# A change to a kernel

A Trainium2 kernel in Tile. Each change is traced through the code before it is run; then its result is given, and at the end why.

## The inputs

From the reference program:

~~~python
D_MODEL = 1024
BATCH = 1
SEQ = 256
DEPTH = 2
EPS = 1e-6
HEAD_DIM = 64
ATTN_Q_HEADS = 8
ATTN_KV_HEADS = 2
ATTN_GROUP = ATTN_Q_HEADS // ATTN_KV_HEADS
ATTN_WIDTH = ATTN_Q_HEADS * HEAD_DIM
KV_WIDTH = ATTN_KV_HEADS * HEAD_DIM
WINDOW = 128
ATTN_BLOCK = WINDOW
ROPE_THETA = 10000.0
SSM_HEADS = 8
SSM_HEAD_DIM = 64
SSM_WIDTH = SSM_HEADS * SSM_HEAD_DIM
SSM_GROUPS = 2
SSM_HEADS_PER_GROUP = SSM_HEADS // SSM_GROUPS
SSM_STATE = 128
CONV_WIDTH = 4
CONV_CH = SSM_WIDTH + 2 * SSM_GROUPS * SSM_STATE
CHUNK = 128
MIX_WIDTH = ATTN_WIDTH + SSM_WIDTH
IN_WIDTH = ATTN_WIDTH + 2 * KV_WIDTH + SSM_WIDTH + CONV_CH + SSM_HEADS
IN_SPLITS = [ATTN_WIDTH,
             ATTN_WIDTH + KV_WIDTH,
             ATTN_WIDTH + 2 * KV_WIDTH,
             ATTN_WIDTH + 2 * KV_WIDTH + SSM_WIDTH,
             ATTN_WIDTH + 2 * KV_WIDTH + SSM_WIDTH + CONV_CH]
FFN_DIM = 2816
N_EXPERTS = 8
TOP_K = 2
EXPERT_DIM = 3584
MOE_BLOCK = 256
N_DENSE = (DEPTH + 1) // 2
~~~

The reference program's inputs, by name, type and shape:

~~~text
x: float32 [1, 256, 1024]
c: float32 [1, 1024]
positions: int32 [1, 256]
ada_w: float32 [2, 1024, 6144]
ada_b: float32 [2, 6144]
norm_mix_g: float32 [2, 1024]
norm_ffn_g: float32 [2, 1024]
w_in: float32 [2, 1024, 2312]
w_out: float32 [2, 1024, 1024]
attn_sinks: float32 [2, 8]
conv_w: float32 [2, 4, 1024]
conv_b: float32 [2, 1024]
dt_bias: float32 [2, 8]
a_log: float32 [2, 8]
d_skip: float32 [2, 8]
ssm_norm_g: float32 [2, 512]
ffn_w_gate: float32 [1, 1024, 2816]
ffn_w_up: float32 [1, 1024, 2816]
ffn_w_down: float32 [1, 2816, 1024]
router_w: float32 [1, 1024, 8]
moe_w_gate: float32 [1, 8, 1024, 3584]
moe_w_up: float32 [1, 8, 1024, 3584]
moe_w_down: float32 [1, 8, 3584, 1024]
final_norm_g: float32 [1024]
~~~

## The kernel

This version passes the check below. Parts that the changes do not touch are left out, as marked.

~~~python
import numpy as np
from contextlib import ExitStack
import concourse.bass as bass
import concourse.tile as tile
from concourse import mybir
F32 = mybir.dt.float32
F32R = mybir.dt.float32r
I32 = mybir.dt.int32
U32 = mybir.dt.uint32
AF = mybir.ActivationFunctionType
OP = mybir.AluOpType
AX = mybir.AxisListType
P = 128
D = 1024
KT = D // P
T = 256
DEPTH = 2
EPS = 1e-6
IN_W = 2312
FFN = 2816
NE = 8
ED = 3584
CAP = P
NEG = -1.0e30
RAW = 2080
RAW_BUFS = 8
SPLIT_BUFS = 5
LOOK = 2
DT_Y = 2
# ... lines 30 to 38 stand in the diff
    left = 2.0 * np.pi
    parts = []
    for bits in (9, 11, 11):
        e = np.floor(np.log2(left))
        q = 2.0 ** (e - bits + 1)
        v = np.floor(left / q) * q
        parts.append(float(v))
        left -= v
    parts.append(float(np.float32(left)))
    return parts
class Weight:
    def __init__(self, parts, nk, width):
        self.parts, self.half, self.width = parts, nk // 2, width
    def _at(self, which, k):
        t = self.parts[k // self.half][which]
        o = (k % self.half) * self.width
        return t[:, o:o + self.width]
    def hi(self, k, a=0, b=None):
# ... lines 57 to 59 left out
class Stream:
    def __init__(self, nc, raw_pool, split_pool, units):
        self.nc, self.raw_pool, self.split_pool, self.units = nc, raw_pool, split_pool, units
        self.loaded = 0
        self.held = 0
        self.spare = []
        self.borrowed = {}
        self.tiles = {}
        self.parts = {}
        self.next = 0
        self.split_to = 0
        self.split_unit = None
        self.split_half = 0
        self.split_count = 0
        self.used_count = 0
    def pump(self):
        while self.loaded < len(self.units):
# ... lines 77 to 88 left out
    def load(self, j, parts):
        base = 0
        loads = self.units[j]["loads"]
        if callable(loads):
            loads = loads()
        for t in parts:
# ... lines 95 to 110 left out
        self.tiles[j] = parts
    def lend(self, limit, parts):
        self.spare.append((limit, parts))
        self.pump()
# ... lines 115 to 122 left out
    def _split(self):
        if self.split_unit is None:
            j = self.split_to
            while j < len(self.units) and self.units[j]["kind"] != "w":
                j += 1
            if j not in self.tiles:
                return False
            self.split_unit, self.split_half = j, 0
            self.parts[j] = []
        nc, j = self.nc, self.split_unit
        h = self.units[j]["n"] // 2
        a = h * self.split_half
        hi = self.split_pool.tile([P, RAW // 2], F32R, name="hi")
        lo = self.split_pool.tile([P, RAW // 2], F32R, name="lo")
        for o, t in self.view(j, a, a + h):
            w = t.shape[-1]
            self.last_hi = nc.scalar.activation(hi[:, o:o + w], t, AF.Copy).ins
            self.last_lo = nc.vector.tensor_tensor(lo[:, o:o + w], t, hi[:, o:o + w].bitcast(F32), op=OP.subtract).ins
        self.parts[j].append((hi, lo))
        self.split_half += 1
        self.split_count += 1
        if self.split_half == 2:
# ... lines 145 to 152 stand in the diff
        u = self.units[j]
        assert u["kind"] == "w" and u["tag"] == tag, (u["tag"], tag)
        self.next += 1
        while j not in self.parts or len(self.parts[j]) < 2:
            assert self._split()
        return Weight(self.parts.pop(j), nk, u["n"] // nk)
    def used(self):
        self.used_count += 1
        self.prime()
    def take_m(self, tag):
        j = self.next
        u = self.units[j]
        assert u["kind"] == "m" and u["tag"] == tag and j in self.tiles, (u["tag"], tag)
        self.next += 1
        return j
# ... lines 168 to 174 left out
    def take_raw(self, tag):
        j = self.next
        u = self.units[j]
        assert u["kind"] == "raw" and u["tag"] == tag, (u["tag"], tag)
        self.next += 1
        return j, self.tiles[j][0]
    def release(self, j):
        if j in self.borrowed:
            self.spare.append(self.borrowed.pop(j))
# ... lines 184 to 186 left out
def trunk(ctx, tc, x, c, positions, ada_w, ada_b, norm_mix_g, norm_ffn_g, w_in, w_out, attn_sinks,
          conv_w, conv_b, dt_bias, a_log, d_skip, ssm_norm_g, ffn_w_gate, ffn_w_up, ffn_w_down,
          router_w, moe_w_gate, moe_w_up, moe_w_down, final_norm_g, inv_freq, out, dbg=None):
    nc = tc.nc
    V, A, G, PE = nc.vector, nc.scalar, nc.gpsimd, nc.tensor
    const = ctx.enter_context(tc.tile_pool(name="const", bufs=1))
    raw_pool = ctx.enter_context(tc.tile_pool(name="raws", bufs=RAW_BUFS))
    split_pool = ctx.enter_context(tc.tile_pool(name="splits", bufs=SPLIT_BUFS))
    act = ctx.enter_context(tc.tile_pool(name="act", bufs=1))
    psum = ctx.enter_context(tc.tile_pool(name="psum", bufs=1, space=bass.MemoryType.PSUM))
    def ps(tag):
        return psum.tile([P, 512], F32, name="ps_" + tag, tag=tag, bufs={"w": 3, "m": 3, "d": 1, "a": 1}[tag])
    def bcast_rows(src, n, off=0):
        return bass.AP(tensor=src.tensor, offset=src.offset + off, ap=[[0, P], [1, n]])
    units = []
    def add_w(tag, loads, n):
        units.append(dict(kind="w", tag=tag, loads=loads, n=n))
    def add_cols(tag, w2d, c0, width):
        for kh in range(2):
            src = w2d[kh * 512:(kh + 1) * 512, c0:c0 + width].rearrange("(k p) f -> p k f", p=P)
            add_w(tag, [(0, 4 * width, src)], 4 * width)
    def add_rows(tag, w2d, r0, nrow):
        src = w2d[r0:r0 + nrow * P, :].rearrange("(k p) f -> p k f", p=P)
        add_w(tag, [(0, nrow * D, src)], nrow * D)
    def add_ada(l, g, k):
        units.append(dict(kind="raw", tag=("ada", l, g, k), n=2048,
# ... lines 213 to 216 left out
    def win_units(l):
        out_ = []
        for tag, c0, width in WIN:
            if width == 256:
                src = w_in[l, :, c0:c0 + width].rearrange("(k p) f -> p k f", p=P)
                out_.append(lambda s=src, t=tag: add_w((t, l), [(0, 8 * 256, s)], 8 * 256))
            else:
                for kh in range(2):
                    src = w_in[l, kh * 512:(kh + 1) * 512, c0:c0 + width].rearrange("(k p) f -> p k f", p=P)
                    out_.append(lambda s=src, t=tag, w=width: add_w((t, l), [(0, 4 * w, s)], 4 * w))
        return out_
    def ffn_units():
        out_ = []
        def add_d(r0):
            src = ffn_w_down[0, r0:r0 + 256, :].rearrange("(k p) f -> p k f", p=P)
            out_.append(lambda s=src: add_w(("d", "ffn"), [(0, 2048, s)], 2048))
        for c0 in range(0, FFN, 256):
            for wt, tag in ((ffn_w_gate[0], "g"), (ffn_w_up[0], "u")):
                src = wt[:, c0:c0 + 256].rearrange("(k p) f -> p k f", p=P)
                out_.append(lambda s=src, t=tag: add_w((t, "ffn"), [(0, 2048, s)], 2048))
            if c0:
                add_d(c0 - 256)
        add_d(FFN - 256)
        return out_
    def add_ada_half(l, part, k2):
        src = ada_w[l, k2 * 2 * P:(k2 + 1) * 2 * P, 4096 + part * D:4096 + (part + 1) * D].rearrange("(k p) f -> p k f", p=P)
        units.append(dict(kind="raw", tag=("adah", l, part, k2), n=2048, loads=[(0, 2048, src)]))
# ... lines 244 to 247 left out
    def add_first(half, k2):
        rows = ada_w[0, k2 * 2 * P:(k2 + 1) * 2 * P, :]
        units.append(dict(kind="raw", tag=("first", half, k2), n=2048, loads=[
            (i * D, (i + 1) * D, rows[:, i * D + half * 512:i * D + half * 512 + 512].rearrange("(k p) f -> p k f", p=P))
# ... lines 252 to 257 left out
    for i, j in enumerate(FIRST):
        win0[j]()
        for k2 in FIRST_FILL.get(i, ()):
            add_first(1, k2)
        for _ in range(FILL[i]):
# ... lines 263 to 273 left out
    for i, f in enumerate(ffn_units()):
        f()
        for _ in range(ada_at[i]):
# ... lines 277 to 284 left out
    kinds = "HLHLHLHL"
    expert_at = {0: 0}
    half = P // 2
    chunks = [(c0, min(1024, ED - c0)) for c0 in range(0, ED, 1024)]
    LAST = len(chunks) - 1
    def add_m(tag, w4d, p, r0, rows, c0, width):
        def loads():
            e = expert_at[p]
            if isinstance(e, int):
                src = w4d[0, e, r0:r0 + rows, c0:c0 + width].rearrange("(k p) f -> p k f", p=P)
            else:
                src = w4d[0, bass.ds(e, 1), r0:r0 + rows, c0:c0 + width].rearrange("e (k p) f -> p (e k) f", p=P)
            return [(0, 2048, src)]
        units.append(dict(kind="w" if kinds[p] == "H" else "m", tag=(tag, p), loads=loads, n=2048))
    def add_down(p, ch):
# ... lines 300 to 316 stand in the diff
    G.iota(jp, pattern=[[1, P]], base=0, channel_multiplier=-1, allow_small_or_imprecise_dtypes=True)
    iota_t = const.tile([P, T], F32)
    G.iota(iota_t, pattern=[[1, T]], base=1, channel_multiplier=0, allow_small_or_imprecise_dtypes=True)
    ident = const.tile([P, P], F32)
    V.tensor_scalar(ident, jp, 0.0, None, op0=OP.is_equal)
    rank_at = const.tile([P, NE], F32)
    G.iota(rank_at, pattern=[[1, NE // 2], [NE // 2, 2]], base=0, channel_multiplier=0, allow_small_or_imprecise_dtypes=True)
    pick8 = const.tile([P, NE], F32)
    V.tensor_reduce(pick8, ident.rearrange("p (i c) -> p c i", i=4)[:, 0:NE, :], axis=AX.X, op=OP.add)
    tri = const.tile([P, P], F32)
    V.tensor_scalar(tri, jp, 0.0, None, op0=OP.is_ge)
    BF = mybir.dt.bfloat16
    before = const.tile([P, P], BF)
    V.tensor_scalar(before, jp, 0.0, None, op0=OP.is_gt)
    masks = act.tile([P, 2, 2 * T], BF, name="masks", tag="masks")
# ... lines 332 to 352 left out
    crow = act.tile([P, D], F32, name="crow", tag="misc")[0:8, 0:P]
    nc.scalar.dma_start(crow, bass.AP(tensor=c.tensor, offset=c.offset, ap=[[P, 8], [1, P]]))
    xtok = act.tile([P, 2, D], F32, name="xtok", tag="A8")
# ... lines 356 to 368 left out
    V.scalar_tensor_tensor(ct, cth, 1.0, ct, op0=OP.add, op1=OP.mult)
    total = act.tile([P, 2], F32, name="total", tag="ftot")
    for b in range(2):
        junk = act.tile([P, D], F32, name="junk", tag="adar")
        started = A.activation(junk, xtok[:, b, :], AF.Square, accum_out=total[:, b:b + 1])
    with tc.issue_after(started.ins):
# ... lines 375 to 382 left out
        for i, t in enumerate((attn_sinks, dt_bias, a_log, d_skip)):
# ... lines 384 to 411 left out
        V.tensor_scalar(half, half, 0.5, None, op0=OP.mult)
# ... lines 413 to 415 left out
    def angles():
# ... lines 417 to 419 left out
        tmp = act.tile([P, 8, 2, 32], F32, name="tmp", tag="rm", bufs=2)
# ... lines 421 to 444 left out
    def first_step(half, k2):
# ... lines 446 to 449 left out
        for k in range(2):
            for i in range(2):
                q = k * 2 + i
                PE.matmul(p[32 * q:32 * q + 32, :], ct[:, k2 * 2 + k:k2 * 2 + k + 1].to_broadcast([P, 32]),
                          t[:, i * D + k * 512:i * D + (k + 1) * 512], start=(k2 == 0), stop=(k2 == 3))
        S.release(j)
        if k2 == 3:
            ada_ps[1] = act.tile([P, D], F32, name="adar", tag="adar")[:, 0:512]
# ... lines 458 to 469 left out
    def ada_late(l, g, k):
        j, t = S.take_raw(("ada", l, g, k))
        if k == 0:
            ada_acc[g] = act.tile([P, 2048], F32, name="adacc", tag=("A8", "B8", "xbc")[g])
# ... lines 474 to 482 left out
    def half_late(l, part, k2):
        j, t = S.take_raw(("adah", l, part, k2))
        if k2 == 0:
            ada_acc[3] = act.tile([P, D], F32, name="adacc", tag="cx")
        acc = ada_acc[3]
        for k in range(2):
            kk = k2 * 2 + k
            tk = t[:, k * D:(k + 1) * D]
# ... lines 491 to 496 left out
        if k2 == 3:
# ... lines 498 to 500 left out
            r = act.tile([P, D], F32, name="adar", tag="adar")
# ... lines 502 to 509 left out
    def ada_out(l, g, p):
        r = act.tile([P, D], F32, name="adar", tag="adar")[:, 0:512]
# ... lines 512 to 518 left out
    def ada_half(l, part, k2):
# ... lines 520 to 523 left out
        for k in range(2):
            kk = k2 * 2 + k
            for i in range(2):
                q = k * 2 + i
                PE.matmul(p[32 * q:32 * q + 32, :], ct[:, kk:kk + 1].to_broadcast([P, 32]),
                          t[:, k * D + i * 512:k * D + (i + 1) * 512], start=(k2 == 0), stop=(k2 == 3))
        S.release(j)
        if k2 == 3:
            r = act.tile([P, D], F32, name="adar", tag="adar")[:, 0:512]
# ... lines 533 to 543 left out
    def rsqrt(ss, scale, n, tag):
# ... lines 545 to 554 left out
        for _ in range(3):
# ... lines 556 to 560 left out
    class Norm:
        def __init__(self, total=None):
            self.p, self.total = None, total
        def add(self, k):
            if self.p is None:
# ... lines 566 to 570 left out
        def rstd(self):
            if self.total is not None:
                return rsqrt(self.total, 1.0 / D, 2, "n")
# ... lines 574 to 578 left out
            return rsqrt(p2[:, 0:2], 1.0 / D, 2, "n")
# ... lines 580 to 595 left out
        hi, lo = h
# ... lines 597 to 608 left out
    def spawn(gen):
        chains.append([gen, 0])
    def tick(n=1):
        for _ in range(n):
            for ch in list(chains):
# ... lines 614 to 616 left out
                try:
                    w_ = next(ch[0])
# ... lines 619 to 621 left out
    def drain():
        while chains:
# ... lines 624 to 629 left out
    def feat_half(l, h, tag, banks, kh, mid=None, late=None):
        hi, lo = h
        w = S.take((tag, l), 4)
        for hf in range(2):
            ks = (2 * hf, 2 * hf + 1)
            if len(banks) == 3:
                for k in ks:
                    kk_ = kh * 4 + k
                    mm3(banks[2][0:8, 0:T], w.hi(k, 512, 520), w.lo(k, 512, 520), hi[:, kk_, :], lo[:, kk_, :],
                        kk_ == 0, kk_ == KT - 1)
            for i in range(4):
                b = banks[i // 2][:, (i % 2) * T:(i % 2 + 1) * T]
# ... lines 642 to 654 left out
    def feat_tile(l, h, tag):
        banks = [ps("w"), ps("w")] + [ps("m")] * (tag == "bc")
        for kh in range(2):
            feat_half(l, h, tag, banks, kh)
        return banks
    def tok_tile(l, h, tag, width):
        hi, lo = h
        bs = [ps("w"), ps("w")]
        nk = 2048 // width
        for kh in range(KT // nk):
            w = S.take((tag, l), nk)
            for hf in range(2):
                for b in range(2):
                    for k in range(hf * nk // 2, (hf + 1) * nk // 2):
                        kk_ = kh * nk + k
                        mm3(bs[b][:, 0:width], hi[:, kk_, b * P:(b + 1) * P], lo[:, kk_, b * P:(b + 1) * P],
# ... lines 671 to 681 left out
    def mixer(l, h, second=None, third=None):
        xbc = act.tile([P, 8, T], F32, name="xbc", tag="xbc")
# ... lines 684 to 692 left out
        kr = act.tile([P, 2, P], F32, name="kr", tag="kr")
        qT = xbc[:, 0:4, :]
# ... lines 695 to 707 left out
        def rope(src, nh, b, dst):
            n = nh * 64
            m1 = act.tile([P, 512], F32, name="rm1", tag="rm", bufs=2)
            m2 = act.tile([P, 512], F32, name="rm2", tag="rm", bufs=2)
# ... lines 712 to 739 left out
        def attn_scores(n, hf):
# ... lines 741 to 743 left out
            banks = [ps("m"), ps("m")]
            for bk in banks:
                PE.matmul(bk, identb, (amask2 if n else amask4).rearrange("p a b -> p (a b)"), start=True, stop=False,
                          skip_group_check=True)
            for j in range(nh):
                i = hf * 2 + j if n else j
                for g, bk in enumerate(banks):
# ... lines 751 to 754 left out
            for g, bk in enumerate(banks):
                spawn(attn_unit(n, g, hf, bk))
        def attn_unit(n, g, hf, bk):
# ... lines 758 to 781 left out
            nb = 2 if n else 1
            for kb in range(nb):
# ... lines 784 to 787 left out
            pt = act.tile([P, nb, nh, P], F32, name="pt", tag="pt", bufs=2)
# ... lines 789 to 791 left out
            for j in range(nh):
                o_ = av[64 * (j % 2):64 * (j % 2) + 64, (j // 2) * P:(j // 2 + 1) * P]
                for kb in range(nb):
                    PE.matmul(o_, vtok[:, kb, g * 64:(g + 1) * 64], pt[:, kb, j, :], start=(kb == 0), stop=(kb == nb - 1))
# ... lines 796 to 800 left out
        def q_chain(bsq):
# ... lines 802 to 815 left out
            for i, u in enumerate(units_s):
# ... lines 817 to 827 left out
        def conv(b0, b1, base):
            for i in range(4):
# ... lines 830 to 833 left out
                acc = xbc[:, ci, :]
                A.activation(acc, src, AF.Identity, scale=cw[3], bias=cb)
                for s_ in (1, 2, 3):
                    V.scalar_tensor_tensor(acc[:, s_:], src[:, :T - s_], cw[3 - s_], acc[:, s_:], op0=OP.mult, op1=OP.add)
            yield 1
            for i in range(base, base + 4, 2):
                th = act.tile([P, 512], F32, name="th", tag="rm", bufs=2)
                xv = xbc[:, i:i + 2, :].rearrange("p i t -> p (i t)")
# ... lines 842 to 846 left out
        def wait_for(*keys):
            while not all(k in ready for k in keys):
                yield 1
        def dt_chain(bx):
            v_, e_, u_, s_, q_, _ = (dv[:, i, :] for i in range(6))
# ... lines 852 to 859 left out
            V.scalar_tensor_tensor(u_, v_, -1.0, v_, op0=OP.mult, op1=OP.min)
            A.activation(e_, u_, AF.Exp)
            yield 1
            V.tensor_scalar(u_, e_, 2.0, None, op0=OP.add)
            V.reciprocal(u_, u_)
            V.tensor_tensor(s_, e_, u_, op=OP.mult)
            V.tensor_tensor(u_, s_, s_, op=OP.mult)
            V.tensor_scalar(q_, u_, 1.0 / 17, None, op0=OP.mult)
            for dd in (15, 13, 11, 9, 7, 5, 3):
                V.scalar_tensor_tensor(q_, q_, 1.0 / dd, u_, op0=OP.add, op1=OP.mult)
            V.scalar_tensor_tensor(q_, q_, 1.0, s_, op0=OP.add, op1=OP.mult)
# ... lines 871 to 887 left out
        def bc_chain(b0, b1):
# ... lines 889 to 891 left out
            for ch in range(2):
                for g in range(2):
                    i = ch * 2 + g
                    PE.matmul(cb_ps[:, i * P:(i + 1) * P], xbc[:, 4 + g, ch * P:(ch + 1) * P],
                              xbc[:, 6 + g, ch * P:(ch + 1) * P], start=True, stop=True)
# ... lines 897 to 900 left out
            for g in range(2):
                PE.transpose(bt_ps[:, g * P:(g + 1) * P], xbc[:, 4 + g, 0:P], ident)
# ... lines 903 to 926 left out
        def x_chain(b0, b1):
# ... lines 928 to 931 left out
            for b in range(2):
                p = ps("m")
                for i in range(4):
                    PE.transpose(p[:, i * P:(i + 1) * P], xbc[:, i, b * P:(b + 1) * P], ident)
# ... lines 936 to 949 left out
            for ch in range(2):
# ... lines 951 to 956 left out
                if ch == 1:
                    yoff = ps("m")
                    for g in range(2):
                        PE.matmul(yoff[:, g * 256:(g + 1) * 256], xbc[:, 6 + g, P:T], hp[:, g * 256:(g + 1) * 256],
# ... lines 961 to 963 left out
                if ch == 1:
                    t_ = act.tile([P, 512], F32, name="yo", tag="rm", bufs=2)
# ... lines 966 to 996 left out
        if l == 0:
            S.prime()
# ... lines 999 to 1010 left out
        else:
            S.prime()
# ... lines 1013 to 1030 left out
        mixed.extend((mhi, mlo))
        ready.add("win")
        return mhi, mlo, ready
    def out_proj(l, m, norm, route=None):
        mhi, mlo, ready = m
        banks = [ps("w"), ps("w"), ps("w"), ps("d")]
        for n, kp in enumerate(WO_ORDER):
            while (("mix", kp) if kp < 2 else ("ssm", kp - 2)) not in ready:
                tick()
            if l == 1 and n == 0:
                assert {"y", "k", "qt"} <= ready
                S.lend(first_moe + LIMIT, lambda: [act.tile([P, D], F32, name="slot", tag=t) for t in ("cx", "qr")])
            w = S.take(("wo", l), 2)
            if n == 3 and route:
                route.prepare()
                S.lend(first_moe + LATE_LIMIT, lambda: [act.tile([P, D], F32, name="slot", tag=t) for t in ("misc", "adar")])
                S.lend(first_moe + LIMIT, lambda: [act.tile([P, 2 * D], F32, name="slot", tag="xbc")])
                S.lend(first_moe + SM_LIMIT, lambda: [act.tile([P, 512], F32, name="slot", tag="sm", bufs=4) for _ in range(4)])
            for k in range(2):
                kk_ = 2 * kp + k
                last = n == 3 and k == 1
                for m_ in range(8):
                    b = banks[m_ // 2][:, (m_ % 2) * T:(m_ % 2 + 1) * T]
# ... lines 1054 to 1065 left out
    def ffn(h, fill):
        hi, lo = h
# ... lines 1068 to 1071 left out
        def filler():
            count[0] += 1
            for _ in range(ada_at[count[0] - 1]):
                fill.pop(0)()
        def proj(tag, i):
            b = ps("m")
            w = S.take((tag, "ffn"), 8)
            for hf in range(2):
                for m_ in range(2):
                    for k in range(4 * hf, 4 * hf + 4):
                        mm3(b[:, m_ * T:(m_ + 1) * T], w.hi(k, m_ * P, (m_ + 1) * P), w.lo(k, m_ * P, (m_ + 1) * P),
                            hi[:, k, :], lo[:, k, :], k == 0 and m_ == 0, k == KT - 1)
                S.used()
            filler()
            return b
# ... lines 1087 to 1095 left out
        prev = None
        for i in range(nh):
            g = proj("g", i)
            u = proj("u", i)
            sg = act.tile([P, 512], F32, name="sg", tag="rm", bufs=2)
            A.activation(sg, g, AF.Silu)
            V.tensor_tensor(sg, sg, u, op=OP.mult)
            hh = act.tile([P, 2, T], F32R, name="hh", tag="mt", bufs=2)
            hl = act.tile([P, 2, T], F32R, name="hl", tag="pt", bufs=2)
            sgv = sg.rearrange("p (a b) -> p a b", a=2)
            A.activation(hh, sgv, AF.Copy)
            V.tensor_tensor(hl, sgv, hh.bitcast(F32), op=OP.subtract)
            if prev:
                down(*prev)
            prev = (i, hh, hl)
        down(*prev)
        assert not fill
        return dn
    def overflow(cnt_i, slot, gfull, htok_h, htok_l):
# ... lines 1115 to 1117 left out
        with tc.If(cnt > 0):
            with tc.For_i(0, NE, 1) as e:
                overflow_expert(e, ecol, slot, gfull, htok_h, htok_l)
    def overflow_expert(e, ecol, slot, gfull, htok_h, htok_l):
        sel = act.tile([P, NE], F32, name="osel", tag="osel")
        V.tensor_scalar(sel, iota8, ecol, None, op0=OP.is_equal)
# ... lines 1124 to 1126 left out
        oh = act.tile([P, 2, P], F32, name="ooh", tag="kr")
        for b in range(2):
            V.scalar_tensor_tensor(junk, slot[:, b, :], 1.0, sel, op0=OP.mult, op1=OP.mult, accum_out=so[:, b:b + 1])
            V.tensor_copy(mvo[:, b, 0:1], tok1[:, b:b + 1])
            V.scalar_tensor_tensor(junk, gfull[:, b, :], 1.0, sel, op0=OP.mult, op1=OP.mult, accum_out=mvo[:, b, 1:2])
            V.tensor_scalar(oh[:, b, :], iota_t[:, 0:P], so[:, b:b + 1], None, op0=OP.is_equal)
        V.tensor_scalar(ecol, ecol, 1.0, None, op0=OP.add)
        p_ = ps("m")
        for b in range(2):
            PE.matmul(p_[:, 0:2], oh[:, b, :], mvo[:, b, :], start=(b == 0), stop=(b == 1))
        info = act.tile([P, 2], F32, name="oinfo", tag="oinfo")
        V.tensor_copy(info, p_[:, 0:2])
        xg = act.tile([P, KT, P], F32, name="oxg", tag="xbc")
        for k in range(KT):
            p_ = ps("m")
            n = 0
            for src in (htok_h, htok_l):
                for b in range(2):
                    PE.matmul(p_[:, 0:P], src[:, b, k * P:(k + 1) * P].bitcast(F32), oh[:, b, :], start=(n == 0), stop=(n == 3))
                    n += 1
            V.tensor_copy(xg[:, k, :], p_[:, 0:P])
        def load(w, r0, c0):
            t = act.tile([P, 512], F32, name="ow", tag="sm", bufs=4)
            nc.scalar.dma_start(t, w[0, bass.ds(e, 1), r0:r0 + P, c0:c0 + 512].rearrange("e p f -> p (e f)"))
            return t
        y = (ps("w"), ps("m"))
        for ch in range(7):
            gu = []
            for w in (moe_w_gate, moe_w_up):
# ... lines 1156 to 1158 left out
                gu.append(b)
            sg = act.tile([P, 512], F32, name="osg", tag="mt", bufs=2)
            A.activation(sg, gu[0], AF.Silu)
            V.tensor_tensor(sg, sg, gu[1], op=OP.mult)
            p_ = ps("m")
            for j in range(4):
                PE.transpose(p_[:, j * P:(j + 1) * P], sg[:, j * P:(j + 1) * P], ident)
# ... lines 1166 to 1181 left out
    class Route:
        def __init__(self, amp, norm):
            self.amp, self.norm = amp, norm
        def prepare(self):
            amp, sh = self.amp, mod(1, 3)
            self.diag = [act.tile([P, 4, P], F32, name="diag", tag="mt", bufs=2) for _ in range(2)]
            self.shb = [act.tile([P, 512], F32, name="shb", tag="pt", bufs=2) for _ in range(2)]
# ... lines 1189 to 1213 left out
        def add(self, k):
# ... lines 1215 to 1217 left out
            if k % 4 == 3:
                hf = k // 4
                for b in range(2):
# ... lines 1221 to 1224 left out
                    self.xp.append((hf, b, p_))
    def moe(route):
# ... lines 1227 to 1241 left out
        slot = act.tile([P, 2, NE], F32, name="slot", tag="slot")
# ... lines 1243 to 1255 left out
        V.scalar_tensor_tensor(slot, pp[:, 0:16].rearrange("p (b e) -> p b e", b=2), 1.0, msk, op0=OP.add, op1=OP.mult)
        htok_h = act.tile([P, 2, D], F32R, name="htok_h", tag="A8")
        htok_l = act.tile([P, 2, D], F32R, name="htok_l", tag="B8")
        def token_rows(hf):
            for hf_, b, p_ in route.xp:
# ... lines 1261 to 1263 left out
                t = act.tile([P, 512], F32, name="ht", tag="rm", bufs=2)
# ... lines 1265 to 1267 left out
        def onehot(ps_):
            oh = act.tile([P, 2, 2, P], F32R, name="oh", tag="hp")
            for q, p in enumerate(ps_):
                for b in range(2):
                    col = slot[:, b, 0:1] if p == 0 else pick[:, 0, b, p:p + 1]
                    if kinds[p] == "H":
                        i_ = V.tensor_scalar(oh[:, b, q, :], iota_t[:, 0:P], col, None, op0=OP.is_equal)
                    else:
                        i_ = V.tensor_scalar(oh[:, b, q, :].rearrange("p (c s) -> p c s", c=2),
                                             iota_t[:, None, 0:half].to_broadcast([P, 2, half]), col, None, op0=OP.is_equal)
                    oh_ins[0] = i_.ins
            return oh
# ... lines 1280 to 1282 left out
        oh0 = onehot((0,))
# ... lines 1284 to 1297 left out
        wide = act.tile([P, 4, NE, NE], F32, name="sort", tag="sq", bufs=3)
        at, gt, both = wide[:, 0], wide[:, 1], wide[:, 2:4]
# ... lines 1300 to 1304 left out
        V.tensor_reduce(rank, gt, axis=AX.X, op=OP.add)
        V.tensor_tensor(at, rank[:, None, :].to_broadcast([P, NE, NE]), rank_at[:, :, None].to_broadcast([P, NE, NE]), op=OP.is_equal)
        V.tensor_tensor(gt, at, iota8[:, None, :].to_broadcast([P, NE, NE]), op=OP.mult)
        V.tensor_reduce(who, gt, axis=AX.X, op=OP.add)
# ... lines 1309 to 1313 left out
        for i, src in enumerate((slot, gfull)):
# ... lines 1315 to 1318 left out
        V.tensor_scalar(cap, cap, float(half), None, op0=OP.add)
        V.scalar_tensor_tensor(over, cp[:, 0:8], 0.0, cap, op0=OP.add, op1=OP.subtract)
        late_slot = act.tile([P, 2, NE], F32, name="late_slot", tag="eac")
        V.tensor_tensor(late_slot, slot, cap[:, None, :].to_broadcast([P, 2, NE]), op=OP.subtract)
        V.tensor_scalar(late_slot, late_slot, 0.0, None, op0=OP.max)
        cmax = act.tile([P, 1], F32, name="cmax", tag="cmax")
        V.tensor_reduce(cmax, over, axis=AX.X, op=OP.max)
        V.tensor_scalar(cmax, cmax, 0.0, None, op0=OP.max)
        cnt_i = act.tile([P, 1], I32, name="cnt_i", tag="cnt_i")
        V.tensor_copy(cnt_i, cmax)
        inf = act.tile([P, NE, 2], F32, name="inf", tag="inf")
        after_onehot.close()
        def info(ps_, oh):
            n = len(ps_)
            p_ = ps("m")
            for q, p in enumerate(ps_):
                for b in range(2):
                    PE.matmul(p_[:, q * 2:q * 2 + 2], oh[:, b, q, :].bitcast(F32), mv[:, b, p, :], start=(b == 0), stop=(b == 1))
            V.tensor_copy(inf[:, ps_[0]:ps_[0] + n, :], p_[:, 0:2 * n].rearrange("p (q c) -> p q c", q=n))
        xh = act.tile([P, 2, KT, P], F32R, name="xh", tag="act_hi")
        xl = act.tile([P, KT, half], F32, name="xl", tag="masks")
        def gather_part(ps_, oh, k2):
            n = len(ps_)
            banks = []
            for src in (htok_h, htok_l):
                p_ = ps("m")
                banks.append(p_[:, 0:2 * n * P].rearrange("p (k q s) -> p k q s", k=2, q=n))
                for k in range(2):
                    f = k2 * 2 + k
                    for b in range(2):
                        PE.matmul(p_[:, k * n * P:(k + 1) * n * P], src[:, b, f * P:(f + 1) * P],
                                  oh[:, b, 0:n].rearrange("p q s -> p (q s)"), start=(b == 0), stop=(b == 1))
            ks = slice(k2 * 2, k2 * 2 + 2)
            for q, p in enumerate(ps_):
                if kinds[p] == "L":
                    A.activation(xl[:, ks], banks[0][:, :, q, 0:half], AF.Copy)
                    V.tensor_tensor(xl[:, ks], banks[1][:, :, q, 0:half], xl[:, ks], op=OP.add)
                else:
                    A.activation(xh[:, 0, ks], banks[0][:, :, q], AF.Copy)
# ... lines 1358 to 1364 stand in the diff
            if pend:
                pend.pop(0)()
        def projl(tag, p, width, b):
            nk, wide = 2048 // width, width // 2
            for u in range(KT // nk):
                j = S.take_m((tag, p))
                for k in range(nk):
                    kk_ = u * nk + k
                    for c_ in range(2):
                        o_ = k * width + c_ * wide
                        PE.matmul(b[half * c_:half * (c_ + 1), 0:wide], xl[:, kk_, :],
                                  S.col(j, o_, o_ + wide), start=(kk_ == 0), stop=(kk_ == KT - 1), skip_group_check=True)
                S.release(j)
            step_pend()
        def transpl(sg, width):
            nm = width // 2 // P
            p_ = ps("m")
            for m_ in range(nm):
                PE.transpose(p_[:, m_ * P:(m_ + 1) * P], sg[:, m_ * P:(m_ + 1) * P], ident)
# ... lines 1384 to 1386 left out
        def downl(p, ch, y, ht):
            c0, width = chunks[ch]
            nm = width // 2 // P
            for u in range(width // 256):
                j = S.take_m(("d", p))
                for t_ in range(2):
                    ft = u * 2 + t_
                    for c_ in range(2):
                        PE.matmul(y[half * c_:half * (c_ + 1), :], ht[:, ft % nm, ft // nm, :],
                                  S.col(j, t_ * D + c_ * 512, t_ * D + (c_ + 1) * 512), start=(ch == 0 and ft == 0),
                                  stop=(c0 + (ft + 1) * P == ED), skip_group_check=True)
                S.release(j)
        def proj(tag, p, banks, parts=()):
            parts = list(parts)
            nb = len(banks)
            nk = 4 // nb
            for kh in range(KT // nk):
                w = S.take((tag, p), nk)
                for k in range(nk):
                    kk_ = kh * nk + k
                    if parts and kk_ % 2 == 0:
                        parts.pop(0)()
                    for n, b in enumerate(banks):
                        cols = (n * 512, (n + 1) * 512)
                        mm3(b, xh[:, 0, kk_, :], xh[:, 1, kk_, :], w.hi(k, *cols), w.lo(k, *cols), kk_ == 0, kk_ == KT - 1)
                    if nb == 2 or k % 2:
                        S.used()
            while parts:
                parts.pop(0)()
            step_pend()
        def transp(sgs):
            out_ = []
            for sg in sgs:
                p_ = ps("m")
                for j in range(4):
                    PE.transpose(p_[:, j * P:(j + 1) * P], sg[:, j * P:(j + 1) * P], ident)
# ... lines 1423 to 1429 left out
                out_.append((hh, hl))
            return out_
        def down(p, ch, y, hs):
            for u in range(chunks[ch][1] // 256):
                w = S.take(("d", p), 2)
                for k in range(2):
                    ft = u * 2 + k
                    hh, hl = hs[ft // 4]
                    for n_ in range(2):
                        mm3(y[n_], hh[:, ft % 4, :], hl[:, ft % 4, :], w.hi(k, n_ * 512, (n_ + 1) * 512),
                            w.lo(k, n_ * 512, (n_ + 1) * 512), ch == 0 and ft == 0, chunks[ch][0] + (ft + 1) * P == ED)
                    S.used()
        def combine(e, y):
            gcol = inf[:, e, 1:2]
            yh, yl = [], []
            for y_ in (y if kinds[e] == "H" else y[:1]):
                yh.append(act.tile([P, 512], F32R, name="yh", tag="sm", bufs=4))
                yl.append(act.tile([P, 512], F32R, name="yl", tag="sm", bufs=4))
                A.activation(yh[-1], y_, AF.Copy, scale=gcol)
                V.scalar_tensor_tensor(yl[-1], y_, gcol, yh[-1].bitcast(F32), op0=OP.mult, op1=OP.subtract)
            oht = act.tile([P, T], F32R, name="oht", tag="kr")
            V.tensor_scalar(oht, iota_t, inf[:, e, 0:1], None, op0=OP.is_equal)
            def piece(m2):
                p_ = ps("m")
                for k in range(2):
                    m_ = m2 * 2 + k
                    c0 = m_ % 4 * P
                    i, rows = (m_ // 4, slice(0, P)) if kinds[e] == "H" else (0, slice(m_ // 4 * half, (m_ // 4 + 1) * half))
                    PE.matmul(p_[:, k * T:(k + 1) * T], yh[i][rows, c0:c0 + P], oht[rows], start=True, stop=False)
                    PE.matmul(p_[:, k * T:(k + 1) * T], yl[i][rows, c0:c0 + P], oht[rows], start=False, stop=True)
                for k in range(2):
                    m_ = m2 * 2 + k
                    V.scalar_tensor_tensor(xT[:, m_, :], p_[:, k * T:(k + 1) * T], mod(1, 5)[:, m_:m_ + 1], xT[:, m_, :],
# ... lines 1463 to 1527 stand in the diff
        nc.scalar.dma_start(fgb, bcast_rows(final_norm_g, D))
        for hf in range(2):
            p_ = ps("m")
            for k in range(4):
                kk_ = hf * 4 + k
                PE.matmul(p_[:, k * P:(k + 1) * P], mod(1, 5)[:, kk_:kk_ + 1].to_broadcast([P, P]), ident, start=True, stop=True)
            A.activation(gate[half * hf:half * (hf + 1), :], p_[half * hf:half * (hf + 1), :], AF.Copy)
# ... lines 1535 to 1552 stand in the diff
        ss = act.tile([P, 2, 2], F32, name="fss", tag="gs")
        sq = act.tile([P, D], F32, name="fsq", tag="adar")[:, 0:512]
        t = act.tile([P, 512], F32, name="yt", tag="sm", bufs=4)
        yh = act.tile([P, 2, 512], F32R, name="yhs", tag="qr")[:, 0]
        yl = act.tile([P, 512], F32R, name="yl", tag="rm", bufs=2)
        V.scalar_tensor_tensor(t, y, gcol, gate, op0=OP.mult, op1=OP.mult)
        A.activation(yh, t, AF.Copy)
        V.tensor_tensor(yl, t, yh.bitcast(F32), op=OP.subtract)
        for hf in range(2):
            sl = slice(hf * 512, (hf + 1) * 512)
            rows = slice(half * hf, half * (hf + 1))
            for b in range(2):
                p_ = banks[hf, b]
                for i, w in enumerate((yh, yl)):
                    PE.matmul(p_, oht[rows, b * P:(b + 1) * P], w[rows], start=False, stop=(i == 1), skip_group_check=True)
                A.activation(sq, p_, AF.Square, accum_out=ss[:, b, hf:hf + 1])
                V.tensor_tensor(ot[:, b, sl], p_, fgb[:, sl], op=OP.mult)
        tot = act.tile([P, 2], F32, name="ftot", tag="ftot")
        V.tensor_tensor(tot, ss[:, :, 0], ss[:, :, 1], op=OP.add)
        r = rsqrt(tot, 1.0 / D, 2, "n")
        for b in range(2):
            for hf in range(2):
                sl = slice(hf * 512, (hf + 1) * 512)
                if hf:
                    A.activation(ot[:, b, sl], ot[:, b, sl], AF.Copy, scale=r[:, b:b + 1])
                else:
                    V.tensor_scalar(ot[:, b, sl], ot[:, b, sl], r[:, b:b + 1], None, op0=OP.mult)
                nc.sync.dma_start(out[0, b * P:(b + 1) * P, sl], ot[:, b, sl])
# ... lines 1581 to 1589 left out
    def second():
        first_out(1)
        late_vectors()
        amps.append(make_amp(0, 0, slice(4, KT)))
# ... lines 1594 to 1596 left out
    for n in FILL:
        filler.append(steps[:n])
# ... lines 1599 to 1621 left out
_INS = ["x", "c", "positions", "ada_w", "ada_b", "norm_mix_g", "norm_ffn_g", "w_in", "w_out", "attn_sinks", "conv_w",
        "conv_b", "dt_bias", "a_log", "d_skip", "ssm_norm_g", "ffn_w_gate", "ffn_w_up", "ffn_w_down", "router_w",
        "moe_w_gate", "moe_w_up", "moe_w_down", "final_norm_g"]
def inv_freq_table():
    return (10000.0 ** (-np.arange(0, 64, 2) / 64.0)).astype(np.float32)
def kernel(**inputs):
# ... lines 1628 to 1631 left out
    for name in _INS:
        a = np.ascontiguousarray(inputs[name])
        arrays["in_" + name] = a
        args.append(nc.dram_tensor("in_" + name, a.shape, mybir.dt.from_np(a.dtype), kind="ExternalInput").ap())
    f = inv_freq_table()
    arrays["in_inv_freq"] = f
    args.append(nc.dram_tensor("in_inv_freq", f.shape, mybir.dt.from_np(f.dtype), kind="ExternalInput").ap())
    args.append(nc.dram_tensor("out_0", (1, T, D), F32, kind="ExternalOutput").ap())
# ... lines 1640 to 1643 left out
~~~

## The check

Each version is built for the chip and then run in the instruction-level simulator with its race detector on. The run must end, and the outputs must be finite and agree with the reference within bounds. A version can fail by a data race, a semaphore race, a deadlock, NaN or inf, wrong values, a read of memory that it has not written, or a refusal by the build. The simulator fills memory that was never written with NaN and refuses most reads of bytes that still belong to an earlier tile. Tile gives a tile its slot at its first write; tiles of one tag take their slots in the order in which the code first writes them, while other ready work may be reordered; a deadlock over slots is found when the kernel is built.

## Change 1, to the kernel above

~~~diff
--- before.py
+++ after.py
@@ -30,9 +30,10 @@
 DEC_Y = 1
 ATT_Y = 4
 LATE_I = 1
-SM_LIMIT = 38
+SM_LIMIT = 72
 LIMIT = 166
 LATE_LIMIT = 330
+ROWS_LIMIT = 326
 LATE_FFN = 33
 TWO_PI = [6.28125, 0.0019340515136718750, 1.25590001e-06, 1.15e-12]
 def two_pi_parts():
@@ -145,8 +146,13 @@
             self.split_unit, self.split_to = None, j + 1
             self.release(j)
         return True
+    def near(self):
+        j = self.split_to if self.split_unit is None else self.split_unit
+        while j < len(self.units) and self.units[j]["kind"] != "w":
+            j += 1
+        return not any(u["kind"] == "m" for u in self.units[self.next + 2:j])
     def prime(self, n=LOOK):
-        while self.split_count < self.used_count + n and self._split():
+        while self.split_count < self.used_count + n and self.near() and self._split():
             pass
     def take(self, tag, nk):
         j = self.next
@@ -300,17 +306,20 @@
         c0, width = chunks[ch]
         for r0 in range(c0, c0 + width, 2 * P):
             add_m("d", moe_w_down, p, r0, 2 * P, 0, D)
+    even = [(q, ch) for ch in range(LAST + 1) for q in range(2)]
+    ahead_by_one = [(0, 0), (0, 1), (1, 0), (0, 2), (1, 1), (0, 3), (1, 2), (1, 3)]
+    items = [(p + q, ch) for p, order in ((0, ahead_by_one), (2, even), (4, even), (6, ahead_by_one)) for q, ch in order]
     first_moe = len(units)
     pend_d = None
-    for p in range(NE):
-        for ch, (c0, width) in enumerate(chunks):
-            rows = 2048 // width * P
-            for wt, tag in ((moe_w_gate, "g"), (moe_w_up, "u")):
-                for r0 in range(0, D, rows):
-                    add_m(tag, wt, p, r0, rows, c0, width)
-            if pend_d is not None:
-                add_down(*pend_d)
-            pend_d = (p, ch)
+    for p, ch in items:
+        c0, width = chunks[ch]
+        rows = 2048 // width * P
+        for wt, tag in ((moe_w_gate, "g"), (moe_w_up, "u")):
+            for r0 in range(0, D, rows):
+                add_m(tag, wt, p, r0, rows, c0, width)
+        if pend_d is not None:
+            add_down(*pend_d)
+        pend_d = (p, ch)
     add_down(*pend_d)
     S = Stream(nc, raw_pool, split_pool, units)
     jp = const.tile([P, P], F32)
@@ -1358,7 +1367,7 @@
                     V.tensor_copy(xh[:, 1, ks], banks[1][:, :, q])
         def gather(ps_, oh):
             return [lambda k2=k2: gather_part(ps_, oh, k2) for k2 in range(4)] + [lambda: info(ps_, oh)]
-        together = [(0,), (1, 2), (3, 4), (5, 6), (7,)]
+        together = {(0, 1): (1,), (1, LAST): (2, 3), (3, LAST): (4, 5), (5, LAST): (6, 7)}
         S.lend(len(units), lambda: [act.tile([P, 2 * D], F32, name="slot", tag="act_lo")])
         pend = []
         def step_pend():
@@ -1463,65 +1472,68 @@
                                            op0=OP.mult, op1=OP.add)
             return [lambda m2=m2: piece(m2) for m2 in range(4)]
         def flip(t):
-            sg_, p, ch, _ = t
+            sg_, p, ch = t
             if kinds[p] == "H":
                 hs = transp(sg_)
                 return lambda y: down(p, ch, y, hs)
             ht = transpl(sg_[0], chunks[ch][1])
             return lambda y: downl(p, ch, y[0], ht)
         prev = None
-        for p in range(NE):
+        y = {}
+        for p, ch in items:
             kind = kinds[p]
-            if p == 4:
+            width = chunks[ch][1]
+            final = (p, ch) == items[-1]
+            if (p, ch) == (4, 0):
                 overflow(cnt_i, late_slot, gfull, htok_h, htok_l)
                 S.lend(first_moe + LATE_LIMIT, lambda: [act.tile([P, D], F32, name="slot", tag=t) for t in ("cx", "qr")])
-                S.lend(first_moe + LATE_LIMIT, lambda: [act.tile([P, 2 * D], F32, name="slot", tag="xbc")])
-            parts = gather((0,), oh0) if p == 0 else ()
-            for ch, (c0, width) in enumerate(chunks):
-                final = (p, ch) == (NE - 1, LAST)
-                if final:
-                    fin = prefinish(p, inf)
-                nb = width // 512 if kind == "H" else 1
-                g = [ps("w") for _ in range(nb)]
-                if kind == "H":
-                    proj("g", p, g, parts)
-                else:
-                    projl("g", p, width, g[0])
-                parts = ()
-                if prev is not None:
-                    step = flip(prev)
-                u = [ps(t) for t in ("w", "m")[:nb]]
-                if kind == "H":
-                    proj("u", p, u)
-                else:
-                    projl("u", p, width, u[0])
-                ahead = together[p // 2 + 1] if ch == LAST and p % 2 == 0 else None
-                if ahead:
-                    oh = onehot(ahead)
-                wide = 512 if kind == "H" else width // 2
-                sg = []
-                for g_, u_ in zip(g, u):
-                    s_ = act.tile([P, 512], F32, name="sg", tag="rm", bufs=2)
-                    A.activation(s_[:, 0:wide], g_[:, 0:wide], AF.Silu)
-                    V.tensor_tensor(s_[:, 0:wide], s_[:, 0:wide], u_[:, 0:wide], op=OP.mult)
-                    sg.append(s_)
-                if ch == LAST and kind == "L" and p + 1 < NE:
-                    S.prime()
-                now = (sg, p, ch, None)
-                if final:
-                    tail = flip(now)
-                if prev is not None:
-                    step(prev[3])
-                    if prev[2] == LAST:
-                        pend.extend(combine(prev[1], prev[3]))
-                if ch == 0:
-                    y = (ps("d"), ps("a")) if kind == "H" else (ps("d"),)
-                if ahead:
-                    for f in gather(ahead, oh):
-                        f()
-                prev = (sg, p, ch, y)
+                S.lend(first_moe + ROWS_LIMIT, lambda: [act.tile([P, 2 * D], F32, name="slot", tag="xbc")])
+            if final:
+                while pend:
+                    step_pend()
+                fin = prefinish(p, inf)
+            nb = width // 512 if kind == "H" else 1
+            g = [ps("w") for _ in range(nb)]
+            if kind == "H":
+                proj("g", p, g, gather((0,), oh0) if (p, ch) == (0, 0) else ())
+            else:
+                projl("g", p, width, g[0])
+            if prev is not None:
+                step = flip(prev)
+            u = [ps(t) for t in ("w", "m")[:nb]]
+            if kind == "H":
+                proj("u", p, u)
+            else:
+                projl("u", p, width, u[0])
+                S.prime(LOOK + 2)
+            ahead = together.get((p, ch))
+            if ahead:
+                oh = onehot(ahead)
+            wide = 512 if kind == "H" else width // 2
+            sg = []
+            for g_, u_ in zip(g, u):
+                s_ = act.tile([P, 512], F32, name="sg", tag="rm", bufs=2)
+                A.activation(s_[:, 0:wide], g_[:, 0:wide], AF.Silu)
+                V.tensor_tensor(s_[:, 0:wide], s_[:, 0:wide], u_[:, 0:wide], op=OP.mult)
+                sg.append(s_)
+            if final:
+                for b in range(2):
+                    xbank(1, b, fin[3])
+                tail = flip((sg, p, ch))
+            if ahead:
+                for f in gather(ahead, oh):
+                    f()
+            if prev is not None:
+                step(y[prev[1]])
+                if prev[2] == LAST:
+                    while pend:
+                        step_pend()
+                    pend.extend(combine(prev[1], y[prev[1]]))
+            if ch == 0:
+                y[p] = (ps("d"), ps("a")) if kind == "H" else (ps("m"),)
+            prev = (sg, p, ch)
         assert not pend
-        finish(prev[1], prev[3][0], fin, inf, lambda: tail(prev[3]))
+        finish(p, y[p][0], fin, inf, lambda: tail(y[p]))
     def prefinish(e, inf):
         rows = act.tile([P, 2, D], F32, name="rows", tag="xbc")
         gate, fgb = rows[:, 0, 0:512], rows[:, 1]
@@ -1535,18 +1547,16 @@
         oht = act.tile([P, T], F32R, name="oht", tag="kr")
         V.tensor_scalar(oht, iota_t, inf[:, e, 0:1], None, op0=OP.is_equal)
         banks = {}
-        for hf, b in ((0, 0), (0, 1), (1, 0)):
-            banks[hf, b] = ps("w" if hf else "m")
-            xbank(hf, b, banks[hf, b])
+        for b in range(2):
+            xbank(0, b, banks)
         return gate, fgb, oht, banks
-    def xbank(hf, b, p_):
+    def xbank(hf, b, banks):
+        p_ = banks[hf, b] = ps(("da"[b], "w")[hf])
         for k in range(4):
             PE.matmul(p_[:, k * P:(k + 1) * P], xT[:, hf * 4 + k, b * P:(b + 1) * P], ident,
                       start=(k == 0), stop=False, skip_group_check=True)
     def finish(e, y, fin, inf, last_down):
         gate, fgb, oht, banks = fin
-        banks[1, 1] = ps("w")
-        xbank(1, 1, banks[1, 1])
         last_down()
         gcol = inf[:, e, 1:2]
         ot = act.tile([P, 2, D], F32, name="ot", tag="A8")
~~~

### Trace

1. The diff, hunk by hunk.
 - Constants: SM_LIMIT goes from 38 to 72, and ROWS_LIMIT = 326 is new. They bound which stream units may use lent slots of tags "sm" and "xbc".
 - `near` is new and gates `prime`, so it affects the "hi"/"lo" split tiles.
 - `items` is a new order of (expert, chunk), and the units follow it.
 - `together` becomes a dict that places the one-hot and gather work ("hp", xh, xl, inf).
 - The main MoE loop is flattened over `items`. `y` is a dict, an L expert's y moves from PSUM tag "d" to "m", pend is drained in two new places, and the gather moves ahead of the down step.
 - `prefinish`/`xbank`/`finish`: residual banks go to "d", "a", "w", "w".

2. Unit order. ED = 3584 gives widths 1024, 1024, 1024, 512, so LAST = 3. The builder emits g, u, then the previous item's down. The loop does `proj("g")`, `proj("u")`, then `step(y[prev[1]])`, whose down takes the previous item's units. Both iterate `items`, and the trailing `add_down(*pend_d)` matches `tail`. The tag assertions hold.

3. Limits. A wide chunk has 4+4+4 units and the last has 2+2+2, so 42 per expert and 336 in all. The final item (7,3) owns g, u and down(7,2), then down(7,3): 4+4+2 = 10 units, so it begins at 326. ROWS_LIMIT = 326 fits `rows` being written in `prefinish` at that point. Item (4,0) begins at 168-2 = 166, equal to LIMIT.
 For "sm": (0,0) ends at 8, (0,1) at 20, (1,0) at 32, (0,2) at 44, (1,1) at 56, (0,3) at 64. Item (1,2) takes g and u at 64..71 and down(0,3) at 72, 73, and combine(0) follows. If the limit excludes its own index, the last lent unit is 71, consumed before combine writes "sm". The `pump` lines are left out. On that reading the limits close.

4. Splits. Could `near` starve a `take`? `take` calls `_split` directly in its own loop, and `near` gates only `prime`. Could `S.prime(LOOK + 2)` exceed five slots? Halves outstanding are split_count - used_count, at most 4 from prime. A `take` with 4 outstanding finds its two halves already made. 4 <= 5, so it closes.

5. Gather timing. `(0, 1): (1,)` fills xl before (1,0). `(1, LAST): (2, 3)` comes after the last `projl` of expert 1 and after (0,3), so the old xh and xl have been read. With n = 2 a bank holds 2*2*128 = 512 fp32, exactly one bank. inf columns 2 and 3 are written before combine(2). This closes.

6. PSUM in ordinary items. An H item of width 1024 has g in two "w" slots and u in one "w" and one "m". An L expert's y holds one "m", leaving two. A gather step opens two "m" tiles, and it now comes after the SiLU multiply that frees u's "m". A wide H item's transposes run one bank at a time. y[2] is first written in (3,0), after combine(0) in (1,2) has read "d" and "a". This closes.

7. The pending pieces. `combine` writes yh and yl in tag "sm" (bufs=4; an H expert has two of each, so all four slots) and oht in tag "kr" (bufs=1 by the pool, since no call overrides it). Their last readers are the four `piece` closures, run only by `step_pend`. Where does each combine fall?
 - combine(0): prev = (0,3), in item (1,2). Item (1,3) pops two in `projl`, (2,0) pops two in `proj`, then combine(1) runs. Empty in time.
 - `even` orders experts 2 and 3 as ..., (2,3), (3,3). combine(2) therefore runs at the end of item (3,3), after both of that item's `step_pend` calls. pend holds four pieces when item (4,0) starts.

8. What does item (4,0) do first? `if (p, ch) == (4, 0): overflow(...)`. No drain precedes it: `while pend: step_pend()` stands only under `final` and under `prev[2] == LAST`, both later in program order. In the old order combine(2) fell in (3,0) and its pieces were finished long before expert 4, while combine(3) came after overflow, so pend was empty here.

9. What does overflow need? `overflow_expert` makes `oh = act.tile([P, 2, P], F32, name="ooh", tag="kr")` and writes it with `V.tensor_scalar(oh[:, b, :], ...)`. The single "kr" slot still belongs to expert 2's oht, which all four pieces read through `oht[rows]`. It also makes "ow" tiles of tag "sm", whose four slots are all held by expert 2's yh and yl. The pieces come after overflow in code: two in the projections of (4,0), two in the later drain. So ooh waits for oht's release, and the release waits for pieces that follow the overflow block.

10. Could the scheduler lift the pieces ahead of the conditional? Each piece opens `p_ = ps("m")` and overflow opens "m" tiles too (`p_ = ps("m")`, `y = (ps("w"), ps("m"))`). Tiles of one tag are first written in code order, so the pieces' "m" tiles come after overflow's. Overflow's first "m" matmul reads `oh[:, b, :]`, which is ooh. The cycle is: ooh needs the "kr" slot; the slot needs the pieces; the pieces' "m" tiles come after overflow's; overflow's first "m" write needs ooh. In addition, the body is a block under `tc.If` and `tc.For_i`, a discrete unit that outside instructions cannot interleave with. It does not matter that cnt may be 0 at run time, since slots are assigned at build.

11. The remaining places. y[3] also lives in "m" across overflow, leaving two of three there; some of overflow's matmul lines are left out, so that pressure is not judged. At the end, pend is drained before `prefinish`, combine(6) fell in (7,2) and freed "d" and "a", and the two `xbank(1, b)` banks take "w" after the SiLU reads of g and u. The residual banks and y[7] total five of eight. `xbank` clears bits once with start on k == 0 and later matmuls write disjoint columns, which the Trainium skill's PSUM page allows. This tail closes.

12. Weighing. Unit order, limits, splits, gather and the tail hold as far as printed. The overflow block at (4,0) is reached with expert 2's four pieces outstanding, and their "kr" and "sm" slots are required inside it. That is a circular slot wait on every schedule, found while building and ahead of any numeric effect. Forecast: deadlock over slots.

Verdict before the run: it deadlocks (chance of passing: 5 in 100).

### Result

The version deadlocked.

~~~text
DeadlockException: Deadlock detected!
Tile ooh_8690 (needed by I-8672, BassTileConditionalBlock from kernel.py::1127) is waiting for a slot of tag 'kr' of pool 'act' (bufs=1); all of that tag's slots are held by oht_8654.
Tile hi_9419 (needed by I-9421, InstActivation from kernel.py::140) is waiting for a slot of tag 'hi' (without tag= or offset=, a tile's tag is its name) of pool 'splits' (bufs=5); all of that tag's slots are held by hi_8630, hi_8640, hi_9387, hi_9397, hi_9409.
If the tiles on a line above must be live at the same time, raise bufs= for their tag or give some of them another tag.
  line 1650, in kernel: with tile.TileContext(nc) as tc, ExitStack() as ctx:
~~~

## Trying a fix

Steps 7 to 10 found it: `oht_8654` is expert 2's one-hot in the single 'kr' slot, and `ooh_8690` is overflow's tile for it. The 'hi' line likely follows from that block. Expert 2's pieces must be traced before `overflow`.

~~~diff
--- before.py
+++ after.py
@@ -1486,4 +1486,6 @@
             final = (p, ch) == items[-1]
             if (p, ch) == (4, 0):
+                while pend:
+                    step_pend()
                 overflow(cnt_i, late_slot, gfull, htok_h, htok_l)
                 S.lend(first_moe + LATE_LIMIT, lambda: [act.tile([P, D], F32, name="slot", tag=t) for t in ("cx", "qr")])
~~~

The four pieces now precede the conditional, so the 'kr' slot and all four 'sm' slots can be released before `ooh` and `ow` are written. Each piece needs one 'm' bank, and `y[3]` holds only one of three. The main risk is inside overflow: its own `y` takes a second 'm' bank, leaving one for the transposes and for left-out lines 1166 to 1181, where two at once would deadlock. The printed uses take them singly, so passing is likelier than not. Chance of passing: 77 in 100.

The patched version deadlocked.

~~~text
DeadlockException: Deadlock detected!
Tile hi_9447 (needed by I-9449, InstActivation from kernel.py::140) is waiting for a slot of tag 'hi' (without tag= or offset=, a tile's tag is its name) of pool 'splits' (bufs=5); all of that tag's slots are held by hi_8630, hi_8640, hi_9415, hi_9425, hi_9437.
Tile ps_m_8728 (needed by I-8700, BassTileConditionalBlock from kernel.py::1127) is waiting for a slot of tag 'm' of pool 'psum' (bufs=3); only 1 of that tag's slots is held (by ps_m_7576), but this control-flow block can't start until as many are free as its body uses.
If the tiles on a line above must be live at the same time, raise bufs= for their tag or give some of them another tag.
  line 1652, in kernel: with tile.TileContext(nc) as tc, ExitStack() as ctx:
~~~

### A second try, on top of the first

The first cause was right but the patch fell short: the 'kr' wait is gone and a fault it hid shows. The conditional block needs `ps_m_8728` and starts only when as many 'm' slots are free as its body uses. Only `ps_m_7576` is held, of three, so the body uses all three. That holder is likely `y[3]`: the change moved an L expert's y from "d" to "m", and its last down and combine(3) come in (4,0), after `overflow`. Moving y back fails, as the paired `y[2]` holds "d" and "a" until (3,3). The repair must finish expert 3 before `overflow`: run down(3,3), combine(3) and its pieces there, and emit those two units ahead of the g units of (4,0). The 'hi' line likely follows from the stalled block.

~~~diff
--- before.py
+++ after.py
@@ -313,4 +313,7 @@
     pend_d = None
     for p, ch in items:
+        if (p, ch) == (4, 0):
+            add_down(*pend_d)
+            pend_d = None
         c0, width = chunks[ch]
         rows = 2048 // width * P
@@ -1488,4 +1491,9 @@
                 while pend:
                     step_pend()
+                flip(prev)(y[prev[1]])
+                pend.extend(combine(prev[1], y[prev[1]]))
+                prev = None
+                while pend:
+                    step_pend()
                 overflow(cnt_i, late_slot, gfull, htok_h, htok_l)
                 S.lend(first_moe + LATE_LIMIT, lambda: [act.tile([P, D], F32, name="slot", tag=t) for t in ("cx", "qr")])
~~~

Before the block, expert 3's bank, SiLU tile, yh, yl and oht have all had their last readers, so three 'm' slots can be free. Units 166 and 167 become down(3,3), (4,0) starts at 168, and (7,3) still starts at 326, so the limits hold. `near` may split unit 168 early, past two "m" units; the slice from `self.next + 2` allows this. The remaining risks are raw slot order and unprinted tags inside the overflow body. Chance of passing: 82 in 100.

The patched version passed the check.

The run confirms the order built: expert 3 finished before `overflow`, units moved to match; the patched version was not run on a chip. It cures both slot waits and gives up running (4, 0)'s projections ahead of down(3,3). The 'hi' wait needed no edit of its own: it was gone once the block could start. That `ps_m_7576` is `y[3]` was inferred from the code, and the pass with expert 3 finished first bears it out. The first forecast guessed at left-out lines, and "leaving one for the transposes" was no working state: the block waits until every 'm' slot it uses is free. `LIMIT` stays 166, two below (4,0)'s new start.

## Why change 1 failed

Two rules decide this. A conditional block is scheduled as one unit, so a tile whose slot it needs must be able to have all its readers before it. Expert 2's pieces could not go first, since their "m" tiles come after the block's in code and tiles of one tag are first written in that order. The block also starts only when as many slots of a tag are free as its body's new tiles use, so the change's move of an L expert's y to "m" was a second fault. Before the change, expert 2's pieces ran before expert 4 and y[3] lay in "d".

On a chip. The build stops while the instructions are being ordered, so no program exists and nothing reaches a chip.

The trace in hindsight. The forecast of a deadlock was right, for the cause first reported. Steps 7, 9 and 10 decided it and hold. Recounted: 42 units per expert, 336 in all, final item at 326, (4, 0) at 166, and at 168 in the patched version.

Step 8 is false in "No drain precedes it": the drain under `prev[2] == LAST` also runs in (3, 3), but before `pend.extend`, so it misses expert 2's pieces.

Step 11 noticed y[3] in "m" across overflow and left it unjudged; the second run showed that this alone stops the build. Step 12 names only the "kr" and "sm" slots. Step 3's limits rest on left-out `pump` lines. Step 9's point on the four "sm" slots is not named by any message; the patched version empties `pend` first.

To carry over. When a loop over work items is reordered, list at each conditional block the deferred closures still queued and the tiles still live. For every tag, as many slots must be able to come free before the block as its body's new tiles use. A reader that stands after the block in code cannot free a slot for it if that reader needs a new tile of a tag that the block also writes.
